# A change to a kernel

A Trainium2 kernel in raw Bass. Each change is traced through the code before it is run; then its result is given, and at the end why.

## The inputs

From the reference program:

~~~python
D_MODEL = 1024
BATCH = 1
SEQ = 512
DEPTH = 1
N_HEADS = 8
HEAD_DIM = 64
V_DIM = 2 * HEAD_DIM
QK_WIDTH = N_HEADS * 2 * HEAD_DIM
ATTN_WIDTH = N_HEADS * V_DIM
LRU_WIDTH = D_MODEL
LRU_BLOCKS = 8
LRU_BLOCK = LRU_WIDTH // LRU_BLOCKS
CONV_WIDTH = 4
LRU_C = 8.0
D_FF = 4 * D_MODEL
N_BUCKETS = 32
MAX_DISTANCE = 128
Q_BLOCK = 128
EPS = 1e-6
IN_WIDTH = 3 * QK_WIDTH // 2 * 0 + QK_WIDTH + QK_WIDTH + ATTN_WIDTH + 2 * LRU_WIDTH + 2 * D_MODEL
BRANCH_WIDTH = D_MODEL // 2
N_BRANCH = 3
CONV_WIDTH_2 = BRANCH_WIDTH
CONV_K = 3
FOX_HEADS = BRANCH_WIDTH // HEAD_DIM
SWA_HEADS = BRANCH_WIDTH // HEAD_DIM
SWA_KV_HEADS = 2
SWA_GROUP = SWA_HEADS // SWA_KV_HEADS
WINDOW = 128
BLOCK = 128
MAX_DISTANCE_2 = WINDOW
MEM_LEN = 256
X_HEADS = 4
X_HEAD_DIM = D_MODEL // X_HEADS
_FF_RAW = -(-8 * D_MODEL // 3)
D_FF_2 = -(-_FF_RAW // 256) * 256
RMS_EPS = 1e-6
NEG_INF = -1e30
_drawn_inputs = setup_inputs
def setup_inputs(seed=0):
    out = dict(first_inputs(seed))
    for name, value in second_inputs(seed + 1).items():
        if name != "x":
            out[name + "_2"] = value
    return out
def setup_inputs(seed=0):
    import zlib
    import numpy as np
    out = dict(_drawn_inputs(seed))
    spreads = {}
    factors = {'lambda_q1': 29.455,
     'lambda_k2': 2.918,
     'b_rg_a': 8.0,
     'b_rg_x': 8.0,
     'forget_bias_2': 31.384,
     'sink_2': 8.0,
     'rel_bias_2': 2.722,
     'xattn_norm_g_2': 8.0,
     'mem_norm_g_2': 5.62,
     'ffn_norm_g_2': 3.867}
    for name, (base, spread) in spreads.items():
        noise = np.random.default_rng([zlib.crc32(name.encode()), seed]).standard_normal(out[name].shape)
        drawn = base * np.exp(spread * noise) if base else spread * noise
        out[name] = jnp.asarray(drawn.astype(out[name].dtype))
    for name, factor in factors.items():
        out[name] = (out[name] * factor).astype(out[name].dtype)
    return out
~~~

## The kernel

This version passes the check below. Parts that the changes do not touch are left out, as marked.

~~~python
import math
from contextlib import ExitStack
import numpy as np
import concourse.bass as bass
from concourse import mybir
F32 = mybir.dt.float32
F32R = mybir.dt.float32r
ALU = mybir.AluOpType
ACT = mybir.ActivationFunctionType
AX = mybir.AxisListType
P = 128
S = 512
D = 1024
DC = D // P
NB = S // P
# ... lines 16 to 28 left out
PHASES = [
# ... lines 30 to 47 left out
    ("ffn_tail", 1, [8] * 12 + [6] * 8),
# ... lines 49 to 85 left out
class Causal:
    def __init__(self, parts):
        self.jobs = [(part, j) for j in range(NB) for part in range(parts)]
# ... lines 89 to 92 left out
    def queries(self, j):
        return list(range(j, NB))
class Window(Causal):
# ... lines 96 to 99 left out
    def queries(self, j):
        return [j, j + 1] if j + 1 < NB else [j]
# ... lines 102 to 112 left out
def program(nc, x, out, w, causal_rows, window_rows):
    units = Units()
    with ExitStack() as top:
# ... lines 116 to 126 left out
        S_ = Sems()
# ... lines 128 to 149 left out
        ident = sb("ident", [P, P])
# ... lines 151 to 162 left out
        SUM, NMAX, RS = sb("SUM", [P, 8]), sb("NMAX", [P, 8]), sb("RS", [P, 8])
# ... lines 164 to 176 left out
        NZC, HZC = 64, 72
        def par(name, i):
            return PARAM[:, bass.ds(column[name] + i, 1)]
        psum = [top.enter_context(nc.psum_tensor(f"bank{i}", [P, S], F32)) for i in range(8)]
        STAT, OUTB = psum[4], psum[7]
        WORK = [psum[5], psum[6]]
# ... lines 183 to 186 left out
        XTOK = sb("XTOK", [P, NB, D])
        DIAG = sb("DIAG", [P, S])
        SQT = sb("SQT", [P, D])
        SSQ = sb("SSQ", [P, NB])
# ... lines 191 to 203 left out
        def attention_memory(tag, parts, cols):
# ... lines 205 to 212 left out
            m["VH"] = sb(tag + "VH", [P, parts, NB, P], F32R)
            m["VL"] = sb(tag + "VL", [P, parts, NB, P], F32R)
# ... lines 215 to 265 left out
        MTOK = sb("MTOK", [P, MEM // P, D])
# ... lines 267 to 273 left out
        XPR = sb("XPR", [P, NB, MEM])
# ... lines 275 to 279 left out
        YG = sb("YG", [P, 2, S])
        YTOK = sb("YTOK", [P, NB, D])
# ... lines 282 to 285 left out
        XBANK = [WORK[0], WORK[1], psum[2], psum[3]]
# ... lines 287 to 295 left out
        def own_rows(part):
            return slice(64 * part, 64 * part + 64)
# ... lines 298 to 306 left out
        def _(sp):
            def load(name, it, j, pieces):
                s, c = units.use(name, it, j)
                sp.wait_ge(S_[f"unit_cut{s}"], 4 * c - 4)
                for p0, pn, k0, src, c0 in pieces:
                    kn, cn = src.shape[1], src.shape[2]
                    sp.dma_start(RAW[p0:p0 + pn, s, k0:k0 + kn, c0:c0 + cn], src).then_inc(S_[f"landed{s}"], 16)
# ... lines 314 to 317 left out
            sp.dma_start(VROWS[0:r, 0, :], w[name].rearrange("(r c) -> r c", c=P)).then_inc(S_["gain_landed"], 16)
            def load_x(half):
                sp.dma_start(XTOK[:, :, half * S:(half + 1) * S],
# ... lines 321 to 325 left out
            load("qkv", 0, 1, cols(w["w_in"], D))
            load("qkv", 0, 2, cols(w["w_in"], D * 2))
            n = 0
            for rows, side in ((ROWS_A, 0), (ROWS_B, 1)):
                at = 0
                for name, r in rows:
# ... lines 332 to 334 left out
                    sp.dma_start(VROWS[at:at + r, side, :], w[name].rearrange("(r c) -> r c", c=P)
                                 ).then_inc(S_["rows_landed"], 16)
                    at, n = at + r, n + 1
                if side:
                    for g in ("q_norm_g", "k_norm_g"):
                        for half in range(2):
                            sp.dma_start(VROWS[at:at + 1, 1, 64 * half:64 * half + 64],
# ... lines 342 to 345 left out
            for j in range(3):
                load("qkv", 1, j, cols(w["w_in"], P + D * j))
            sp.wait_ge(*once("brow_rows"))
            sp.dma_start(scr, BROW[:]).then_inc(S_["brow_then_mem"], 16)
            sp.wait_ge(S_["brow_then_mem"], 16)
            for h in range(2):
                sp.dma_start(BIAS1[:, h, :], toeplitz_of(h, 0)).then_inc(S_[f"bias_landed{h}"], 16)
            for h in range(2, HEADS):
                for j in range(3):
                    load("qkv", h, j, cols(w["w_in"], h * P + D * j))
# ... lines 356 to 359 left out
            load("first", 0, 0, cols(w["w_in"], D * 3))
            load("first", 0, 1, cols(w["w_in"], D * 4))
            for n in range(DC - 1):
                load_gates("rnn", n, 0)
                load("rnn", n, 1, cols(w["w_in"], D * 3 + (n + 1) * P))
                load("rnn", n, 2, cols(w["w_in"], D * 5 + n * P))
                load("rnn", n, 3, cols(w["w_proj_attn"], n * P))
                load("rnn", n, 4, cols(w["w_in"], D * 4 + (n + 1) * P))
            load_gates("rnn_last", DC - 1, 0)
            load("rnn_last", 0, 1, cols(w["w_in"], D * 6 - P))
            load("rnn_last", 0, 2, cols(w["w_proj_attn"], D - P))
            for e in range(DC):
                load("merge1", e, 0, cols(w["w_in"], D * 6 + e * P))
# ... lines 373 to 376 left out
            for g in range(0, 4):
                for j in range(8):
                    load("mlp", g, j, cols(w["w_up"], g * D + j * P))
                for j in range(8):
                    load("mlp", g, 8 + j, cols(w["w_down"], j * P, row=g * D))
# ... lines 382 to 402 left out
            for e in range(0, DC):
                for j in range(3):
                    load("merge2", e, j, cols(w["w_in_2"], e * P + (C_GATE + D * j)))
                load("merge2", e, 3, cols(wb, e * P))
                load("merge2", e, 4, [(64 * k, 64, 0, wb[D + 256 * k:D + 256 * k + 256, bass.ds(e * P, P)]
                                       .rearrange("(k p) n -> p k n", p=64), 0) for k in range(2)])
            for i in range(2):
                for j in range(4):
                    load("out2", i, j, cols(w["w_mix_out_2"], i * 4 * P + j * P))
                if i == 0:
                    sp.wait_ge(S_["mgc_lo"], DC)
                    sp.dma_start(MTOK[:], w["mem_2"].rearrange("(t p) d -> p t d", p=P)
                                 ).then_inc(S_["brow_then_mem"], 16)
            for h in range(0, 4):
                for j in range(2):
                    load("cross", h, j, cols(w["w_xq_2"], h * 2 * P + P * j))
                for j in range(4):
                    load("cross", h, 2 + j, cols(w["w_xkv_2"], h * 2 * P + (D * (j // 2) + P * (j % 2))))
            for i in range(2):
                for j in range(4):
                    load("xout", i, j, cols(w["w_xo_2"], i * 4 * P + j * P))
            for g in range(0, 2):
                for j in range(8):
                    load("ffn", g, 2 * j, cols(w["w_ffn_gate_2"], g * D + j * P))
                    load("ffn", g, 2 * j + 1, cols(w["w_ffn_up_2"], g * D + j * P))
                for j in range(8):
                    load("ffn", g, 16 + j, cols(w["w_ffn_down_2"], j * P, row=g * D))
            for j in range(6):
                load("ffn_tail", 0, 2 * j, cols(w["w_ffn_gate_2"], 2 * D + j * P))
# ... lines 432 to 443 stand in the diff
                pool.sem_inc(S_[f"unit_cut{s}"], 4)
                pool.sem_inc(S_[f"hi_made{s}"], 1)
            nc.gpsimd.memset(ident[:], 0.0).then_inc(once("ident_clear")[0], 1)
            nc.gpsimd.memset(ones[:], 1.0).then_inc(once("ones_made")[0], 1)
            nc.gpsimd.memset(above[:], 0.0).then_inc(once("above_clear")[0], 1)
            pool.wait_ge(*once("ident_clear"))
            nc.gpsimd.affine_select(out=ident[:], in_=ident[:], compare_op=ALU.not_equal, fill=1.0, base=0,
                                    pattern=[[-1, P]], channel_multiplier=1).then_inc(once("ident_made")[0], 1)
            pool.wait_ge(*once("above_clear"))
            nc.gpsimd.affine_select(out=above[:], in_=above[:], compare_op=ALU.is_ge, fill=MASKED, base=0,
                                    pattern=[[-1, P]], channel_multiplier=1).then_inc(once("above_made")[0], 1)
            pool.wait_ge(*once("above_made"))
            nc.gpsimd.tensor_scalar(ABOVER[:], above[:], 1.0, 1.0, ALU.mult, ALU.mult).then_inc(once("above_cut")[0], 1)
            nc.gpsimd.memset(gate[:], 0.0).then_inc(once("gate_clear")[0], 1)
            def clear_keys(tag, M, zeros):
                nc.gpsimd.memset(zeros, 0.0).then_inc(S_["zeros"], 1)
                pool.wait_ge(S_["zeros"], {"a": 1, "f": 2}[tag])
                for part in range(2):
                    rows = other_rows(part)
# ... lines 463 to 466 left out
            def clear_values():
                for half in ("VH", "VL"):
                    for part in range(2):
                        nc.gpsimd.tensor_scalar(M2[half][:, part, :, other_rows(part)],
                                                M2["QN"][:, 0, 0:S // 2].rearrange("p (j e) -> p j e", j=NB),
                                                1.0, 1.0, ALU.mult, ALU.mult).then_inc(S_["f_q_clear"], 1)
                pool.wait_ge(S_["f_q_clear"], 6)
            def cut(name, it, j):
# ... lines 475 to 482 left out
                for part in range(parts):
                    own_tiles = slice(part * k // parts, (part + 1) * k // parts)
# ... lines 485 to 494 left out
                    own.link(G.tensor_tensor(LOGT[:, 5, :], LOGT[:, 5, :], LOGT[:, 4, :], ALU.mult))
                    own.link(G.tensor_scalar(LOGT[:, 5, :], LOGT[:, 5, :], 1.0, 1 / k, ALU.mult, ALU.add))
                own.link(G.tensor_tensor(LOGT[:, 5, :], LOGT[:, 5, :], LOGT[:, 6, :], ALU.mult))
                own.link(G.tensor_scalar(LOGT[:, 2, :], LOGT[:, 2, :], 0.0, 1.0, ALU.max, ALU.mult))
                own.link(G.tensor_scalar(LOGT[:, 5, :], LOGT[:, 5, :], 2.0, 1.0, ALU.mult, ALU.mult))
                own.link(G.tensor_tensor(LOGT[:, 2, :], LOGT[:, 2, :], LOGT[:, 5, :], ALU.add))
                own.mark(G.tensor_scalar(small[:, HZC:HZC + 8], LOGT[:, 2, :], 2.0, 1.0, ALU.mult, ALU.mult))
                own.link(G.tensor_scalar(small[:, NZC:NZC + 8], LOGT[:, 2, :], -4.0, 1.0, ALU.mult, ALU.mult))
                pool.sem_inc(S_["decay_series"], 1)
            for name, it, j in units.order:
                if (name, it, j) == ("qkv", 4, 1):
                    decay_scales()
                if (name, it, j) == ("mlp", 1, 0):
                    pool.wait_ge(S_["mg_lo"], DC)
                    clear_keys("f", M2, M2["QN"][:, 0, :])
                    clear_values()
                if (name, it, j) == ("qkv", 1, 2):
                    pool.wait_ge(S_["a_qk_lo"], 4)
                if (name, it, j) == ("qkv", 2, 1):
                    pool.wait_ge(S_["a_probs"], NB)
# ... lines 515 to 520 stand in the diff
            for s in range(SLOTS):
                pe.sem_inc(S_[f"product{s}"], 1)
            def product(name, it, j, hi, lo, n=S, ready=None):
                s, c = units.use(name, it, j)
                tiles = units.tiles[name][j]
                parts = 4 if tiles == DC else 2
                pe.wait_ge(S_[f"unit_cut{s}"], 4 * c - 4 + 4 // parts)
                pe.wait_ge(S_[f"taken{s}"], c - 1)
                for k in range(tiles):
                    if k and k % (tiles // parts) == 0:
                        pe.wait_ge(S_[f"unit_cut{s}"], 4 * c - 4 + (4 // parts) * (1 + k * parts // tiles))
                    if ready:
                        ready(k)
                    mm(psum[s][:, 0:n], WH[:, s, k, :], hi(k), start=(k == 0), stop=False)
                    yield
                    mm(psum[s][:, 0:n], WH[:, s, k, :], lo(k), start=False, stop=False)
                    yield
                    last = mm(psum[s][:, 0:n], WL[:, s, k, :], hi(k), start=False, stop=(k == tiles - 1))
                    if k == tiles - 1:
# ... lines 540 to 560 left out
            def x_transposed(e):
# ... lines 562 to 565 left out
                for t in range(NB):
                    last = nc.tensor.transpose(XBANK[e % 4][:, t * P:(t + 1) * P], XTOK[:, t, e * P:(e + 1) * P],
                                               ident[:])
                last.then_inc(S_["xt_done"], 1)
            def parameters():
                pe.wait_ge(S_["rows_landed"], 16 * N_ROW_LOADS)
                pe.wait_ge(*once("gain_taken"))
                na, nb = sum(r for _, r in ROWS_A), sum(r for _, r in ROWS_B) + 2
                nc.tensor.transpose(OUTB[:, 0:na], VROWS[0:na, 0, :], ident[0:na, 0:na])
                nc.tensor.transpose(OUTB[:, 96:96 + nb], VROWS[0:nb, 1, :], ident[0:nb, 0:nb]
                                    ).then_inc(once("par_done")[0], 1)
            def bias_rows():
# ... lines 578 to 580 left out
                mm(WORK[0][0:8, :], TAB[:, 0, :], ONEHOT[:, 0:512], start=True, stop=True)
                mm(WORK[1][0:8, 0:128], TAB[:, 0, :], ONEHOT[:, 512:640], start=True, stop=True)
                mm(WORK[1][0:8, 128:512], TAB[:, 1, :], ONEHOT[:, 640:1024], start=True, stop=True
# ... lines 584 to 588 left out
            def v_transpose(tag, M, h):
# ... lines 590 to 594 left out
                for j in range(NB):
                    last = nc.tensor.transpose(OUTB[:, j * P:(j + 1) * P], M["VR"][:, j * P:(j + 1) * P], ident[:])
                last.then_inc(S_[tag + "_vt"], 1)
            def transpose_probs(tag, M, kind, h, n):
# ... lines 599 to 602 left out
                pe.wait_ge(S_[tag + "_probs"], h * NB + blocks[-1] + 1)
                for b, i in enumerate(blocks):
                    at = kind.offset(i) + (j - kind.first(i)) * P
                    last = nc.tensor.transpose(WORK[n % 2][:, b * P:(b + 1) * P], M["PR"][:, part, at:at + P],
                                               ident[:])
                last.then_inc(S_[tag + "_pt"], 1)
            def values(tag, M, kind, h, n):
# ... lines 610 to 614 left out
                for v, p in (("VH", "TH"), ("VH", "TL"), ("VL", "TH")):
                    last = mm(OUTB[:, q0:q0 + wide], M[v][:, part, j, :], M[p][:, n % 2, 0:wide],
# ... lines 617 to 620 left out
            def attend(tag, M, kind, h, steps, share, add_bias=None, stats=None, late_stat=None):
# ... lines 622 to 625 left out
                for t in range(8):
# ... lines 627 to 632 left out
                    bank = WORK[t % 2][:, 0:k1 - k0]
# ... lines 634 to 652 left out
                pe.wait_ge(S_[tag + "_v_lo"], v_cut)
                if kind is KIND_SWA:
                    pe.wait_ge(S_[tag + "_out_taken"], h + 1)
                if kind is KIND1:
                    run(steps, share[2][0])
                    if stats:
                        stats(1)
                    run(steps, share[2][1])
                else:
                    run(steps, share[2])
                for n in range(J):
                    run(steps, share[3][n] if kind is KIND_SWA else share[3])
                    values(tag, M, kind, h, n)
                    if n + 2 < J:
                        transpose_probs(tag, M, kind, h, n + 2)
                run(steps)
            def qk_stat1(h, n, side):
                pe.wait_ge(S_["a_qk_sq"], 2 * h + 1 + side)
                stat("a", n + side, halves[:], M1["SQ"][:, side, :])
# ... lines 672 to 678 stand in the diff
            queries0, keys0 = from_h("qkv", 0, 0, cut_of("n1")), from_h("qkv", 0, 1)
            for e in range(DC):
                run(queries0, 3)
                if e < 4:
                    x_transposed(e + 4)
                if e >= 3:
                    run(keys0, 3)
            run(keys0)
            pe.wait_ge(S_["n1_x"], 5)
            values0 = from_h("qkv", 0, 2)
            run(values0, 3)
            parameters()
            pe.wait_ge(S_["n1_diag"], NB)
            mm(STAT[:], ones[:], DIAG[:], start=True, stop=True).then_inc(norm_event("n1", "stat", 0)[0], 1)
            run(values0, 3)
            bias_rows()
            run(values0, 6)
            pe.wait_ge(*norm_event("n1", "std", 1))
            qk_stat1(0, 0, 0)
# ... lines 698 to 700 left out
            mm(OUTB[:], halves[:], M1["SQ"][:, 1, :], start=True, stop=True).then_inc(S_["a_stat"], 1)
# ... lines 702 to 708 left out
            mm(OUTB[:, 160:176], ones[0:1, :], SROW[0:1, 0:16], start=True, stop=True).then_inc(once("lam_done")[0], 1)
# ... lines 710 to 733 left out
            def rnn_gates(n):
# ... lines 735 to 740 left out
                for k, bank in enumerate((psum[s], WORK[0])):
# ... lines 742 to 796 left out
            for bank, (at_hi, at_lo) in ((0, (96, 64)), (1, (32, 0))):
                mm(WORK[bank][:], PLACE[:, at_hi:at_hi + P], FCH[:], start=True, stop=False)
                last = mm(WORK[bank][:], PLACE[:, at_lo:at_lo + P], FCL[:], start=False, stop=True)
# ... lines 800 to 802 left out
            def decay(h, t, part, i, bank, k0, k1):
# ... lines 804 to 807 left out
                return mm(WORK[t % 2][:, i * P:(i + 1) * P], identr[:], ABOVER[:], start=False, stop=True,
# ... lines 809 to 821 left out
            for j in range(NB):
                last = nc.tensor.transpose(OUTB[:, j * P:(j + 1) * P], M2["VR"][:, j * P:(j + 1) * P], ident[:])
# ... lines 824 to 829 left out
            for e in range(0, DC):
# ... lines 831 to 837 left out
                for k in (4, 5, 6, 7, 0, 1, 2, 3):
                    bank, y = (psum[s], YC) if k < 4 else (WORK[0], YF)
# ... lines 840 to 848 left out
            def mem_transposed(m):
# ... lines 850 to 854 left out
                for t in range(MEM // P):
                    last = nc.tensor.transpose(WORK[m % 2][:, t * P:(t + 1) * P],
                                               MTOK[:, t, m * P:(m + 1) * P], ident[:])
# ... lines 858 to 865 left out
            mm(OUTB[:, 0:MEM], ones[:], ACCM[:], start=True, stop=True).then_inc(once("mem_stat")[0], 1)
# ... lines 867 to 873 left out
            def cross_values(h):
# ... lines 875 to 879 left out
                for mb in range(2):
                    for c in range(2):
                        last = nc.tensor.transpose(OUTB[:, (2 * mb + c) * P:(2 * mb + c + 1) * P],
                                                   XV[:, c, mb * P:(mb + 1) * P], ident[:])
                last.then_inc(S_["x_vt"], 1)
            def cross(h, steps, scores_fill, turn_fill):
# ... lines 886 to 889 left out
                for i in range(NB):
# ... lines 891 to 894 left out
                    bank = WORK[i % 2][:, 0:MEM]
# ... lines 896 to 904 left out
                for mb in range(2):
                    for i in range(NB):
                        last = nc.tensor.transpose(WORK[mb][:, i * P:(i + 1) * P], XPR[:, i, mb * P:(mb + 1) * P],
                                                   ident[:])
# ... lines 909 to 912 left out
                for mb in range(2):
                    pe.wait_ge(S_["x_pt_hi"], 2 * h + mb + 1)
                    pe.wait_ge(S_["x_pt_lo"], 2 * h + mb + 3)
                    for c, bank in enumerate((OUTB, STAT)):
# ... lines 917 to 927 left out
                for rows in fronts:
                    for _k in range(3 * 6):
                        next(rows)
                        yield
            ahead = front_rows()
            cross(3, ahead, (4, 4, 4, 12), (6, 6))
            run(ahead)
            for rows in fronts:
                run(rows)
            for e in range(2, DC):
                run(from_pair("xout", e // 4, e % 4, XO))
            def ffn_group(name, g, first=False):
                wide = len(units.tiles[name]) // 2 - 4
                for j in range(2 * wide):
                    run(from_h(name, g, j, cut_of("n5") if first and j == 0 else None))
                    if first and j == 0:
                        norm_stat("n5", "n4")
                base = 16 if name == "ffn_tail" else 8 * g
                for j in range(DC):
# ... lines 947 to 961 stand in the diff
            ffn_group("ffn_tail", 0)
            pe.wait_ge(*norm_event("n6", "acc", DC + 1))
# ... lines 964 to 969 stand in the diff
            own = Chain(act, S_["act_own"])
            def norm_chunk(tag, e, parity):
                x_e = X[:, bass.ds(e, 1), :]
                A(HH[:, bass.ds(e, 1), :], x_e, ACT.Copy, scale=par(GAIN[tag], e)).then_inc(norm_event(tag, "hh", 0)[0], 1)
                act.wait_ge(*norm_event(tag, "acc", e + 1))
                A(SQS[tag][:, parity:parity + 1, :], x_e, ACT.Square).then_inc(norm_event(tag, "sq", 0)[0], 1)
            def norm_root(tag):
                act.wait_ge(*norm_event(tag, "stat", 1))
                A(STD[tag][:], STAT[:], ACT.Sqrt, bias=EPSC[:], scale=1.0 / D).then_inc(norm_event(tag, "std", 0)[0], 1)
            def rsqrt_stat(tag, n, scale, dst, bank=STAT):
                act.wait_ge(S_[tag + "_stat"], n + 1)
                A(dst, bank[:], ACT.Ln, bias=EPSC[:], scale=scale).then_inc(S_[tag + "_stat_free"], 1)
                act.wait_ge(S_[tag + "_stat_free"], n + 1)
                A(dst, dst, ACT.Exp, scale=-0.5).then_inc(S_[tag + "_root"], 1)
            def probs_hi(tag, M, kind, h, n):
                wide = len(kind.queries(kind.jobs[n][1])) * P
                act.wait_ge(S_[tag + "_pt"], h * len(kind.jobs) + n + 1)
                A(M["TH"][:, n % 2, 0:wide], WORK[n % 2][:, 0:wide], ACT.Copy).then_inc(S_[tag + "_pt_hi"], 1)
            def exps(tag, M, kind, h, v_hi, after=None):
                for t in range(8):
# ... lines 990 to 993 left out
                    if kind is KIND1:
                        A(pr, pr, ACT.Exp, bias=NMAX[:, t:t + 1], scale=-1.0, accum_out=SUM[:, t:t + 1]
                          ).then_inc(S_[tag + "_exp"], 1)
                    else:
                        A(pr, WORK[t % 2][:, 0:wide], ACT.Exp, bias=NMAX[:, t:t + 1], accum_out=SUM[:, t:t + 1]
# ... lines 999 to 1018 left out
            for e in range(DC):
                act.wait_ge(S_["xt_done"], e + 1)
                A(HH[:, e, :], XBANK[e % 4][:], ACT.Copy, scale=par(GAIN["n1"], e)
# ... lines 1022 to 1027 left out
            act.wait_ge(S_["n1_ssq"], NB)
            A(SSQ[:], SSQ[:], ACT.Sqrt, bias=EPSC[:], scale=1.0 / D).then_inc(S_["n1_scale"], 1)
            act.wait_ge(S_["n1_scale"], 2)
            for t in range(NB):
                A(DIAG[:, t * P:(t + 1) * P], ident[:], ACT.Copy, scale=SSQ[:, t:t + 1]).then_inc(S_["n1_diag"], 1)
# ... lines 1033 to 1036 left out
            own.mark(A(BROW[:, 0:512], WORK[0][0:8, :], ACT.Copy))
            A(BROW[:, 512:], WORK[1][0:8, :], ACT.Copy).then_inc(once("brow_rows")[0], 1)
# ... lines 1039 to 1041 left out
            def q_hi(tag, M):
                for part in range(2):
                    rows = own_rows(part)
                    A(M["QS"][rows, part, :], M["QN"][rows, 0, :], ACT.Copy).then_inc(S_[tag + "_qk_hi"], 1)
            def k_hi(tag, M, step):
                copy, part = step // 2, step % 2
                rows = own_rows(part)
                A(M["KH"][other_rows(part) if copy else rows, part, :], M["QN"][rows, 1, :], ACT.Copy
# ... lines 1050 to 1064 left out
            rsqrt_stat("a", 1, 1.0 / 64, M1["RQ"][:, 1, :], OUTB)
# ... lines 1066 to 1068 left out
            A(LOGT[:, 1, :], LOGT[:, 0, :], ACT.Exp, scale=-1.0).then_inc(once("decay_exp")[0], 1)
            def head1(h, last):
                def v_hi():
                    A(M1["VH"][:, 0], OUTB[:].rearrange("p (j e) -> p j e", j=NB), ACT.Copy
# ... lines 1073 to 1098 left out
                A(M1["OSH"][:], M1["SQ"][:, 2, :], ACT.Copy).then_inc(S_["a_o_sq"], 1)
            def out_hi1(h):
                act.wait_ge(S_["a_o_norm"], h + 1)
                A(AO[0][:, bass.ds(h, 1), :], M1["OR"][:].unsqueeze(1), ACT.Copy).then_inc(S_["a_o_hi"], 1)
# ... lines 1103 to 1105 left out
            def conv_hi(n):
                act.wait_ge(S_["xc_raw"], n + 1)
                A(XCH[:], XC[:], ACT.Copy).then_inc(S_["xc_hi"], 1)
# ... lines 1109 to 1113 left out
            def rnn(n, last):
# ... lines 1115 to 1119 left out
                A(RT[:], psum[s][:], ACT.Tanh, bias=small[:, bass.ds(HBA + n, 1)], scale=0.5
                  ).then_inc(S_["gate_tanh"], 1)
                A(IT[:], WORK[0][:], ACT.Tanh, bias=small[:, bass.ds(HBX + n, 1)], scale=0.5
                  ).then_inc(S_["gate_tanh"], 1)
                act.wait_ge(S_["gelu_arg"], n + 1)
                A(G2[:], G2[:], ACT.Tanh, scale=math.sqrt(2 / math.pi)).then_inc(S_["gelu_tanh"], 1)
                act.wait_ge(S_["gate_tanh"], 2 * n + 2)
                own.link(A(TT[:], RT[:], ACT.Tanh, bias=small[:, bass.ds(HZC + n, 1)],
                           scale=small[:, bass.ds(HZC + n, 1)]))
                A(RT[:], RT[:], ACT.Exp, bias=small[:, bass.ds(NZC + n, 1)], scale=small[:, bass.ds(NZC + n, 1)]
# ... lines 1130 to 1140 left out
                A(SG, GA, ACT.Tanh, scale=0.5).then_inc(S_["sg"], 1)
                act.wait_ge(S_["ro_raw"], n + 1)
                A(RO[0][:, bass.ds(n, 1), :], HS[:].unsqueeze(1), ACT.Copy).then_inc(S_["ro_hi"], 1)
# ... lines 1144 to 1146 left out
            for e in range(DC):
                s, c = units.use("merge1", e, 0)
                act.wait_ge(S_[f"taken{s}"], c)
                A(SG, GA, ACT.Tanh, scale=0.5).then_inc(S_["sg"], 1)
                act.wait_ge(S_["mg"], e + 1)
                A(AO[0][:, e, :], MG[:, e, :], ACT.Copy, scale=0.5).then_inc(S_["mg_hi"], 1)
# ... lines 1153 to 1160 left out
            def squares(g, first):
                for j in range(8):
# ... lines 1163 to 1168 left out
                    A(UH[:, j, :], SU[:, j % 2, :], ACT.Copy).then_inc(S_["u_hi"], 1)
# ... lines 1170 to 1185 left out
            A(FE[:], FA[:], ACT.Exp, scale=-1.0).then_inc(once("forget_exp")[0], 1)
# ... lines 1187 to 1196 left out
            def v_hi2(tag):
                for part in range(2):
                    cols = slice(64 * part, 64 * part + 64)
                    A(M2["VH"][:, part, :, cols], OUTB[:].rearrange("p (j e) -> p j e", j=NB)[:, :, cols], ACT.Copy
                      ).then_inc(S_[tag + "_v_hi"], 1)
            def out_hi2(tag, Y, h, first=0):
                act.wait_ge(S_[tag + "_pv"], first + h + 1)
                A(Y[0][:, bass.ds(h, 1), :], OUTB[:].unsqueeze(1), ACT.Copy).then_inc(S_[tag + "_o_hi"], 1)
# ... lines 1205 to 1208 left out
            A(FCH[:], FT[:], ACT.Copy).then_inc(once("forget_cum_hi")[0], 1)
            def yc_hi(c):
                act.wait_ge(S_["yc_raw"], c + 1)
                A(YC[0][:, bass.ds(c, 1), :], CV.unsqueeze(1), ACT.Copy).then_inc(S_["yc_hi"], 1)
# ... lines 1213 to 1234 left out
            def swa(h, last):
                def scale_probs(i):
                    act.wait_ge(S_["f_inverse"], 4 * h + i + 1)
                    at, wide = KIND_SWA.offset(i), (i + 1 - KIND_SWA.first(i)) * P
                    for part in range(2):
                        p = M2["PR"][:, part, at:at + wide]
                        last = A(p, p, ACT.Copy, scale=RS[:, 2 * i + part:2 * i + part + 1])
                    last.then_inc(S_["f_probs"], 1)
                for t in range(8):
# ... lines 1244 to 1247 left out
                    A(pr, pr, ACT.Exp, bias=NMAX[:, t:t + 1], scale=-1.0, accum_out=SUM[:, t:t + 1]
                      ).then_inc(S_["f_exp"], 1)
                    A(SEXP[:, t:t + 1], small[:, bass.ds(SINK + 4 * part + h, 1)], ACT.Exp, bias=NMAX[:, t:t + 1]
# ... lines 1251 to 1253 left out
                scale_probs(NB - 1)
# ... lines 1255 to 1267 left out
            for e in range(0, DC):
# ... lines 1269 to 1273 left out
                A(MGC[0][:, bass.ds(e, 1), :], MX[:, 0:1, :], ACT.Copy).then_inc(S_["mgc_hi"], 1)
            act.preload_act_table(ACT.Sqrt)
            def mem_chunks(e):
                for m in mem_after(e):
                    act.wait_ge(S_["mem_t"], m + 1)
                    A(MEMC[0][:, m, :], WORK[m % 2][:, 0:MEM], ACT.Copy, scale=par("mem_norm_g_2", m)
                      ).then_inc(S_["mem_hi"], 1)
                    act.wait_ge(S_["mem_acc"], m + 1)
                    A(SQM[:, m % 2, :], WORK[m % 2][:, 0:MEM], ACT.Square).then_inc(S_["mem_sq"], 1)
# ... lines 1283 to 1285 left out
            A(STDM[:], OUTB[:, 0:MEM], ACT.Sqrt, bias=EPSC[:], scale=1.0 / D).then_inc(once("mem_std")[0], 1)
            act.preload_act_table(ACT.Exp)
            def cross_cut(h):
                for j in range(2):
                    s, c = units.use("cross", h, j)
                    act.wait_ge(S_[f"taken{s}"], c)
                    A(XQC[0][:, j, :], XQ[:, j, :], ACT.Copy).then_inc(S_["x_q_hi"], 1)
# ... lines 1293 to 1295 left out
                A(XKC[0][:], XK[:], ACT.Copy).then_inc(S_["x_k_hi"], 1)
            cross_cut(0)
            def cross(h, last):
                for i in range(NB):
                    act.wait_ge(S_["x_row_max"], 4 * h + i + 1)
                    A(XPR[:, i, :], WORK[i % 2][:, 0:MEM], ACT.Exp, bias=NMAX[:, i:i + 1], accum_out=SUM[:, i:i + 1]
                      ).then_inc(S_["x_exp"], 1)
                    if i == 0:
                        act.wait_ge(S_["x_vt"], h + 1)
                        A(XVC[0][:], OUTB[:].rearrange("p (m e) -> p m e", m=2), ACT.Copy).then_inc(S_["x_v_hi"], 1)
                for mb in range(2):
                    act.wait_ge(S_["x_pt"], 2 * h + mb + 1)
                    A(XTC[0][:, mb, :], WORK[mb][:], ACT.Copy).then_inc(S_["x_pt_hi"], 1)
# ... lines 1309 to 1311 left out
                for c, bank in enumerate((OUTB, STAT)):
                    A(XO[0][:, bass.ds(2 * h + c, 1), :], bank[:].unsqueeze(1), ACT.Copy
# ... lines 1314 to 1322 left out
            def ffn_group(name, g):
                wide = len(units.tiles[name]) // 2 - 4
                base = 16 if name == "ffn_tail" else 8 * g
                for j in range(wide):
                    s, c = units.use(name, g, 2 * j)
                    act.wait_ge(S_[f"taken{s}"], c)
                    A(FGA[:, j % 2, :], FGA[:, j % 2, :], ACT.Silu).then_inc(S_["ff_silu"], 1)
                    act.wait_ge(S_["ff_raw"], base + j + 1)
                    A(FF[0][:, j, :], FUP[:, j % 2, :], ACT.Copy).then_inc(S_["ff_hi"], 1)
            ffn_group("ffn", 0)
            ffn_group("ffn", 1)
            ffn_group("ffn_tail", 0)
            act.preload_act_table(ACT.Sqrt)
            def gained(e):
                if e >= 2:
                    act.wait_ge(S_["y_t"], e - 1)
                A(YG[:, e % 2, :], X[:, e, :], ACT.Copy, scale=par("final_norm_g_2", e)).then_inc(S_["y_gained"], 1)
            for e in range(DC):
                s, c = units.use("ffn_tail", 0, 12 + e)
                act.wait_ge(S_[f"taken{s}"], c)
                if e < DC - 1:
                    gained(e)
                act.wait_ge(*norm_event("n6", "acc", max(e, 1)))
                A(SQ1[:, e % 2, :], X[:, e, :], ACT.Square).then_inc(norm_event("n6", "sq", 0)[0], 1)
            gained(DC - 1)
# ... lines 1348 to 1356 stand in the diff
            own = Chain(dve, S_["dve_own"])
            for s in range(SLOTS):
                dve.sem_inc(S_[f"taken{s}"], 1)
            for name in ("a_pt_lo", "a_out_taken", "f_pt_lo", "f_out_taken",
                         "m2_fox_taken", "x_pt_lo", "x_pt_lo", "x_out_lo", "x_out_lo"):
                dve.sem_inc(S_[name], 1)
            def take(name, it, j, op):
                s, c = units.use(name, it, j)
                dve.wait_ge(S_[f"product{s}"], c)
                ins = op(psum[s])
                ins.then_inc(S_[f"taken{s}"], 1)
                return ins
            def norm_chunk(tag, e, parity):
                dve.wait_ge(*norm_event(tag, "hh", e + 1))
                V.scalar_tensor_tensor(HL[:, bass.ds(e, 1), :], X[:, bass.ds(e, 1), :], par(GAIN[tag], e),
                                       HH[:, bass.ds(e, 1), :].bitcast(F32), ALU.mult, ALU.subtract
                                       ).then_inc(norm_event(tag, "hl", 0)[0], 1)
                dve.wait_ge(*norm_event(tag, "sq", e + 1))
                dve.wait_ge(*norm_event(tag, "acc", e + 1))
# ... lines 1376 to 1380 left out
            def probs_lo(tag, M, kind, h, n):
                wide = len(kind.queries(kind.jobs[n][1])) * P
                dve.wait_ge(S_[tag + "_pt_hi"], h * len(kind.jobs) + n + 1)
                V.tensor_tensor(M["TL"][:, n % 2, 0:wide], WORK[n % 2][:, 0:wide],
                                M["TH"][:, n % 2, 0:wide].bitcast(F32), ALU.subtract).then_inc(S_[tag + "_pt_lo"], 1)
            def softmax(tag, M, kind, h, row_max, v_lo, combine, between=None, done="_probs", second=None):
                for i in range(NB):
                    for part in range(2):
# ... lines 1389 to 1391 left out
                        row_max(t, part, i, WORK[t % 2][:, 0:wide]).then_inc(S_[tag + "_row_max"], 1)
# ... lines 1393 to 1403 left out
                combine(NB - 1).then_inc(S_[tag + done], 1)
# ... lines 1405 to 1416 left out
            for q in range(4):
                own.mark(V.tensor_copy(IND[32 * q:32 * q + 8, :], ident[32 * q:32 * q + 8, 32 * q:32 * q + 8]))
            own.link(V.tensor_copy(identr[:], ident[:]))
# ... lines 1420 to 1422 left out
            V.tensor_copy(PARAM[:, 0:8], OUTB[:, 0:8]).then_inc(once("gain_taken")[0], 1)
# ... lines 1424 to 1439 left out
            own.mark(V.tensor_copy(PARAM[:, 8:80], OUTB[:, 8:80]))
            own.link(V.tensor_copy(PARAM[:, 96:151], OUTB[:, 96:151]))
# ... lines 1442 to 1461 left out
            def scaled(dst):
                return lambda bank: V.tensor_tensor(dst, bank[:], RSTD[:], ALU.mult)
            def take_qk1(h, side):
                take("qkv", h, side, scaled(M1["QN"][:, side, :]))
# ... lines 1466 to 1481 left out
            def v_lo1():
                V.tensor_tensor(M1["VL"][:, 0], OUTB[:].rearrange("p (j e) -> p j e", j=NB),
                                M1["VH"][:, 0].bitcast(F32), ALU.subtract).then_inc(S_["a_v_lo"], 1)
            def biased_max(M, kind, t, part, i, bank, bias, bound):
                at, wide = kind.offset(i), (i + 1 - kind.first(i)) * P
                return V.tensor_tensor_reduce(out=M["PR"][:, part, at:at + wide], in0=bank, in1=bias, scale=-1.0,
                                              scalar=bound, op0=ALU.add, op1=ALU.min, accum_out=NMAX[:, t:t + 1])
# ... lines 1489 to 1511 left out
            take("qkv", 0, 2, scaled(M1["VR"][:]))
            dve.wait_ge(*once("lam_done"))
            own.mark(V.tensor_copy(small[:, SINK:SINK + 8], OUTB[:, 160:168]))
            own.mark(V.tensor_scalar(small[:, NSINK:NSINK + 8], OUTB[:, 160:168], -1.0, None, ALU.mult))
            V.tensor_copy(small[:, LAMC:LAMC + 1], OUTB[:, 168:169]).then_inc(once("lam_taken")[0], 1)
# ... lines 1517 to 1533 left out
            def head1(h, last):
# ... lines 1535 to 1562 left out
                V.tensor_copy(M1["OR"][:], OUTB[:]).then_inc(S_["a_out_taken"], 1)
                if not last:
                    take("qkv", h + 1, 2, scaled(M1["VR"][:]))
# ... lines 1566 to 1591 left out
            def rnn(n, last):
                gates = rnn_unit(n, 0)
                take(*(("first", 0, 1) if n == 0 else ("rnn", n - 1, 4)), scaled(GT[:]))
# ... lines 1595 to 1608 left out
                take(*rnn_unit(n, 1 if last else 2), scaled(GA))
# ... lines 1610 to 1633 left out
            for e in range(DC):
                take("merge1", e, 0, scaled(GA))
# ... lines 1636 to 1697 left out
            own.link(V.tensor_copy(PLACE0[:, 96:104], ident[0:8, 0:8]))
# ... lines 1699 to 1712 left out
            take(*fox_unit(0, 1), scaled(M2["QN"][:, 1, :]))
# ... lines 1714 to 1721 left out
            def v_lo2(tag):
                for part in range(2):
                    cols = slice(64 * part, 64 * part + 64)
                    V.tensor_tensor(M2["VL"][:, part, :, cols], OUTB[:].rearrange("p (j e) -> p j e", j=NB)[:, :, cols],
                                    M2["VH"][:, part, :, cols].bitcast(F32), ALU.subtract
                                    ).then_inc(S_[tag + "_v_lo"], 1)
            def out_lo2(tag, Y, h, first=0):
                dve.wait_ge(S_[tag + "_o_hi"], first + h + 1)
                V.tensor_tensor(Y[1][:, bass.ds(h, 1), :], OUTB[:].unsqueeze(1),
                                Y[0][:, bass.ds(h, 1), :].bitcast(F32), ALU.subtract
                                ).then_inc(S_[tag + "_out_taken"], 1)
            def row_max2(t, part, i, bank):
                return V.tensor_reduce(NMAX[:, t:t + 1], bank, AX.X, ALU.max, negate=True)
# ... lines 1735 to 1747 left out
            take(*fox_unit(0, 2), scaled(M2["VR"][:]))
# ... lines 1749 to 1752 left out
            own.mark(V.tensor_scalar(FLEFT[:], WORK[0][:], SIDE[:, 1:2], None, ALU.add))
            own.link(V.tensor_scalar(FRIGHT[:], WORK[1][:], SIDE[:, 0:1], None, ALU.add))
            decay_rows(0)
            take(*conv_unit(0, 0), scaled(CB))
            take(*conv_unit(0, 1), scaled(CC))
            def conv2(c, step):
# ... lines 1759 to 1764 left out
                if step == 1:
                    for back in (1, 2):
                        own.link(V.scalar_tensor_tensor(CV[:, back:], CZ[:, :S - back],
                                                        par("conv_w_2", c + 4 * (2 - back)), CV[:, back:],
# ... lines 1769 to 1776 left out
            def fox(h, last):
                following = [("swa_first", 0, j) if last else fox_unit(h + 1, j) for j in range(3)]
                def between(i):
                    if h == 0 and i == 0:
                        take(*conv_unit(0, 2), scaled(CZ))
# ... lines 1782 to 1790 left out
                take(*following[1], scaled(M2["QN"][:, 1, :]))
# ... lines 1792 to 1800 left out
                take(*following[2], scaled(M2["VR"][:]))
# ... lines 1802 to 1806 left out
            def swa(h, last):
# ... lines 1808 to 1816 left out
                def between(i):
                    if h and i == 0:
                        take(*conv_unit(h, 2), scaled(CZ))
# ... lines 1820 to 1825 left out
                    if not last and i == 2:
                        take(*conv_unit(h + 1, 0), scaled(CB))
                softmax("f", M2, KIND_SWA, h + 4, row_max_sink, None, normalise, between, done="_inverse")
                for n in range(8):
                    probs_lo("f", M2, KIND_SWA, h + 4, n)
                    if n == 3 and not last:
                        take(*conv_unit(h + 1, 1), scaled(CC))
# ... lines 1833 to 1841 left out
            for e in range(0, DC):
                for j in range(3):
                    take("merge2", e, j, scaled(GA2[:, j, :]))
# ... lines 1845 to 1847 left out
                V.tensor_tensor(SG2[:, 1, :], WORK[0][:], SG2[:, 1, :], ALU.mult).then_inc(S_["m2_fox_taken"], 1)
# ... lines 1849 to 1863 left out
            def mem_chunks(e):
                for m in mem_after(e):
                    dve.wait_ge(S_["mem_hi"], m + 1)
                    dve.wait_ge(S_["mem_sq"], m + 1)
                    V.scalar_tensor_tensor(MEMC[1][:, m, :], WORK[m % 2][:, 0:MEM], par("mem_norm_g_2", m),
# ... lines 1869 to 1896 left out
            def cross(h, last):
                for i in range(NB):
                    dve.wait_ge(S_["x_score"], 4 * h + i + 1)
                    V.tensor_reduce(NMAX[:, i:i + 1], WORK[i % 2][:, 0:MEM], AX.X, ALU.max, negate=True
                                    ).then_inc(S_["x_row_max"], 1)
                    if i == 1:
                        dve.wait_ge(S_["x_v_hi"], h + 1)
                        V.tensor_tensor(XVC[1][:], OUTB[:].rearrange("p (m e) -> p m e", m=2), XVC[0][:].bitcast(F32),
# ... lines 1905 to 1907 left out
                x_normalise(h, NB - 1)
                if not last:
                    cross_take(h + 1, "q")
                for mb in range(2):
                    dve.wait_ge(S_["x_pt_hi"], 2 * h + mb + 1)
                    V.tensor_tensor(XTC[1][:, mb, :], WORK[mb][:], XTC[0][:, mb, :].bitcast(F32), ALU.subtract
# ... lines 1914 to 1917 left out
                for c, bank in enumerate((OUTB, STAT)):
# ... lines 1919 to 1935 left out
            def ffn_group(name, g, last):
                wide = len(units.tiles[name]) // 2 - 4
                base = 16 if name == "ffn_tail" else 8 * g
# ... lines 1939 to 1942 left out
                for j in range(wide):
                    take(name, g, 2 * j, scaled(FGA[:, j % 2, :]))
                    if j:
                        lo(j - 1)
                    take(name, g, 2 * j + 1, scaled(FUP[:, j % 2, :]))
# ... lines 1948 to 1950 left out
                    V.tensor_tensor(FUP[:, j % 2, :], FUP[:, j % 2, :], FGA[:, j % 2, :], ALU.mult
                                    ).then_inc(S_["ff_raw"], 1)
                    dve.wait_ge(S_["ff_raw"], base + j + 1)
                lo(wide - 1)
                if not last:
                    for j in range(DC):
                        add_to_x(name, g, 2 * wide + j, j)
            ffn_group("ffn", 0, False)
            ffn_group("ffn", 1, False)
            ffn_group("ffn_tail", 0, True)
            norm_begin("n6", "n5")
            def out_of_bank(e):
                dve.wait_ge(S_["y_t"], e + 1)
                V.tensor_copy(YTOK[:, :, e * P:(e + 1) * P], WORK[e % 2][:].rearrange("p (t f) -> p t f", t=NB)
                              ).then_inc(S_["y_taken"], 1)
            for e in range(DC):
                add_to_x("ffn_tail", 0, 12 + e, e)
                if e:
                    out_of_bank(e - 1)
# ... lines 1970 to 1983 stand in the diff
    from concourse.bass_utils import run_bass_kernel_spmd as run
    nc = bacc.Bacc("TRN2", target_bir_lowering=False, num_devices=1)
    arrays, w = {}, {}
    def give(name, a):
        a = np.ascontiguousarray(a)
        arrays[f"in_{name}"] = a
        return nc.dram_tensor(f"in_{name}", a.shape, mybir.dt.from_np(a.dtype), kind="ExternalInput").ap()
    matrices = {"w_in", "w_rg_a", "w_rg_x", "w_proj_attn", "w_proj_rnn", "w_out", "w_up", "w_down", "rel_bias",
                "w_in_2", "w_branch_2", "w_mix_out_2", "rel_bias_2", "w_xq_2", "w_xkv_2", "w_xo_2",
                "w_ffn_gate_2", "w_ffn_up_2", "w_ffn_down_2", "mem_2", "x"}
    for name in inputs:
        a = np.asarray(inputs[name])
        w[name] = give(name, a.reshape(-1, a.shape[-1]) if name in matrices else a.reshape(-1))
    causal, window = bucket_rows()
    rows = give("causal_buckets", causal), give("window_buckets", window)
    out = nc.dram_tensor("out_0", (1, S, D), F32, kind="ExternalOutput").ap()
    program(nc, w["x"], out.rearrange("a s d -> (a s) d"), w, *rows)
    r = run(nc, [arrays], core_ids=[0])
    return r.results[0]["out_0"]
~~~

## The check

Each version is built for the chip and then run in the instruction-level simulator with its race detector on. The run must end, and the outputs must be finite and agree with the reference within bounds. A version can fail by a data race, a semaphore race, a deadlock, NaN or inf, wrong values, a read of memory that it has not written, or a refusal by the build. The simulator fills memory that was never written with NaN and refuses most reads of bytes that still belong to an earlier tile. The race detector takes semaphore waits and drains, with what follows from them, as order. Queue order serves between TensorE's matmuls and transposes, except in the row-tile case below; on another engine it does not order a compute instruction's write after an earlier compute instruction's read, whatever the distance. It also counts as data races, when nothing orders them, two engines on one PSUM bank and 32-partition quadrant, reads included; two matmuls from different row tiles of one tiling mode into one bank and quadrant; and two Pool instructions in which different Q7 cores both read or both write the same 16 partitions, the cores being counted from each operand's start partition. A wait on an engine's compute instruction covers its earlier compute instructions. Most reads of SBUF or PSUM bytes last written under another tensor's name are refused, padding included.

## Change 1, to the kernel above

~~~diff
--- before.py
+++ after.py
@@ -432,12 +432,10 @@
                 load("ffn_tail", 0, 2 * j + 1, cols(w["w_ffn_up_2"], 2 * D + j * P))
             for j in range(8):
                 load("ffn_tail", 0, 12 + j, cols(w["w_ffn_down_2"], j * P, tiles=6, row=2 * D))
-            stores = (("y_scaled_v", 1, 0, slice(0, D)), ("y_scaled_a", 1, 1, slice(0, D)), ("y_scaled_v", 2, 2, slice(0, D)),
-                      ("y_scaled_a", 2, 3, slice(S, D)), ("y_scaled_v", 3, 3, slice(0, S)))
-            for scaled, n, t, cols in stores:
+            for scaled, n, t in (("y_scaled_v", 2, 0), ("y_scaled_v", 4, 2)):
                 sp.wait_ge(S_[scaled], n)
-                sp.dma_start(out[t * P:(t + 1) * P, cols], YTOK[:, t, cols]).then_inc(S_["out_stored"], 16)
-            sp.wait_ge(S_["out_stored"], 16 * len(stores))
+                sp.dma_start(out[t * P:(t + 1) * P, :], YTOK[:, t, :]).then_inc(S_["out_stored"], 16)
+            sp.wait_ge(S_["out_stored"], 16 * NB)
         @block.gpsimd
         def _(pool):
             for s in range(SLOTS):
@@ -515,6 +513,10 @@
                 cut(name, it, j)
                 if (name, it, j) == ("qkv", 0, 2):
                     clear_keys("a", M1, M1["OR"][:])
+            pool.wait_ge(S_["y_rstd"], 1)
+            pool.wait_ge(S_["y_taken"], DC - 1)
+            nc.gpsimd.tensor_scalar(YTOK[:, 3, 0:D - P], YTOK[:, 3, 0:D - P], NMAX[:, 3:4], 1.0, ALU.mult, ALU.mult
+                                    ).then_inc(S_["y_scaled_p"], 1)
         @block.tensor
         def _(pe):
             mm = nc.tensor.matmul
@@ -672,7 +674,7 @@
             pe.wait_ge(*once("ident_made"))
             pe.wait_ge(S_["gain_landed"], 16)
             nc.tensor.transpose(OUTB[:, 0:8], VROWS[0:8, 0, :], ident[0:8, 0:8]).then_inc(once("gain_done")[0], 1)
-            for _ in range(52):
+            for _ in range(28):
                 nc.tensor.transpose(psum[0][:, 0:P], ident[:], ident[:])
             for e in range(4):
                 x_transposed(e)
@@ -947,15 +949,13 @@
                     run(from_pair(name, g, 2 * wide + j, FF, cut_pair("ff_hi", "ff_lo", base) if j == 0 else None))
                     if name == "ffn_tail" and j:
                         back(j - 1)
-                if name == "ffn_tail":
-                    back(DC - 1)
             def back(e):
                 if e >= 2:
                     pe.wait_ge(S_["y_taken"], e - 1)
                 pe.wait_ge(S_["y_gained"], e + 1)
                 for t in range(NB):
-                    last = nc.tensor.transpose(WORK[e % 2][:, t * P:(t + 1) * P], YG[:, e % 2, t * P:(t + 1) * P],
-                                               ident[:])
+                    bank = OUTB if e == DC - 1 and t % 2 else WORK[e % 2]
+                    last = nc.tensor.transpose(bank[:, t * P:(t + 1) * P], YG[:, e % 2, t * P:(t + 1) * P], ident[:])
                 last.then_inc(S_["y_t"], 1)
             ffn_group("ffn", 0, True)
             ffn_group("ffn", 1)
@@ -964,6 +964,7 @@
             for t in range(NB):
                 last = mm(STAT[:, t:t + 1], ACC1[:, t * P:(t + 1) * P], ones[:, 0:1], start=True, stop=True)
             last.then_inc(norm_event("n6", "stat", 0)[0], 1)
+            back(DC - 1)
         @block.scalar
         def _(act):
             A = nc.scalar.activation
@@ -1348,9 +1349,17 @@
             act.wait_ge(*norm_event("n6", "stat", 1))
             A(RS[:, 0:NB], STAT[:, 0:NB], ACT.Sqrt, bias=EPSC[:], scale=1.0 / D).then_inc(norm_event("n6", "std", 0)[0], 1)
             act.wait_ge(S_["y_rstd"], 1)
-            act.wait_ge(S_["y_taken"], DC)
-            for t, cols in ((1, slice(0, D)), (3, slice(S, D))):
-                A(YTOK[:, t, cols], YTOK[:, t, cols], ACT.Copy, scale=NMAX[:, t:t + 1]).then_inc(S_["y_scaled_a"], 1)
+            act.wait_ge(S_["y_taken"], DC - 1)
+            A(YTOK[:, 1, 0:D - P], YTOK[:, 1, 0:D - P], ACT.Copy, scale=NMAX[:, 1:2]).then_inc(S_["y_scaled_a"], 1)
+            act.wait_ge(S_["y_t"], DC)
+            for t in (1, 3):
+                A(YTOK[:, t, D - P:D], OUTB[:, t * P:(t + 1) * P], ACT.Copy, scale=NMAX[:, t:t + 1]
+                  ).then_inc(S_["y_scaled_a"], 1)
+            for n, t in ((2, 1), (3, 3)):
+                act.wait_ge(S_["y_scaled_a"], n)
+                if t == 3:
+                    act.wait_ge(S_["y_scaled_p"], 1)
+                act.dma_start(out[t * P:(t + 1) * P, :], YTOK[:, t, :]).then_inc(S_["out_stored"], 16)
         @block.vector
         def _(dve):
             V = nc.vector
@@ -1970,14 +1979,17 @@
                 dve.wait_ge(*norm_event("n6", "sq", e + 1))
                 dve.wait_ge(*norm_event("n6", "acc", e + 1))
                 V.tensor_tensor(ACC1[:], ACC1[:], SQ1[:, e % 2, :], ALU.add).then_inc(norm_event("n6", "acc", 0)[0], 1)
-            out_of_bank(DC - 1)
             dve.wait_ge(*norm_event("n6", "std", 1))
             V.reciprocal(NMAX[:, 0:NB], RS[:, 0:NB]).then_inc(S_["y_rstd"], 1)
             dve.wait_ge(S_["y_rstd"], 1)
-            dve.wait_ge(S_["y_taken"], DC)
-            for t, cols in ((0, slice(0, D)), (2, slice(0, D)), (3, slice(0, S))):
-                V.tensor_scalar(YTOK[:, t, cols], YTOK[:, t, cols], NMAX[:, t:t + 1], None, ALU.mult
+            dve.wait_ge(S_["y_taken"], DC - 1)
+            for t in (0, 2):
+                V.tensor_scalar(YTOK[:, t, 0:D - P], YTOK[:, t, 0:D - P], NMAX[:, t:t + 1], None, ALU.mult
                                 ).then_inc(S_["y_scaled_v"], 1)
+                if t == 0:
+                    dve.wait_ge(S_["y_t"], DC)
+                V.tensor_scalar(YTOK[:, t, D - P:D], WORK[(DC - 1) % 2][:, t * P:(t + 1) * P], NMAX[:, t:t + 1], None,
+                                ALU.mult).then_inc(S_["y_scaled_v"], 1)
 _VECTORS = {"conv_b", "b_rg_a", "b_rg_x"}
 def kernel(**inputs):
     import concourse.bacc as bacc
~~~

### Trace

1. Hunks in order.
 - SP stores: five stores, of which the two for t=3 were column-split, become two whole-row stores (t=0 on `y_scaled_v` 2, t=2 on 4). The final `out_stored` wait goes from 16*5 to 16*NB = 64.
 - Pool: after the unit loop, one in-place `tensor_scalar` on YTOK[:, 3, 0:896] with NMAX[:, 3:4], incrementing `y_scaled_p`.
 - PE head: 52 warm-up transposes into psum[0] become 28.
 - PE tail: `back(DC - 1)` leaves `ffn_group` and runs after the n6 statistic. For e=7, odd t go to OUTB (psum[7]) and even t to WORK[1] (psum[6]).
 - ACT tail: scales t=1 columns 0:896, then copies columns 896:1024 of t=1 and t=3 from OUTB, then issues two stores.
 - DVE tail: `out_of_bank(DC - 1)` removed, `y_taken` wait becomes 7, and four scalings replace three.

2. Warm-up. `nc.tensor.transpose(psum[0][:, 0:P], ident[:], ident[:])` writes a bank that the unit products later open with `start=(k == 0)`. No printed line reads the warm-up result. The waits before it, `ident_made` and `gain_landed`, are kept. Fewer trips only change time.

3. PE order around the last chunk. In `ffn_tail`, j=1..7 call `back(0)`..`back(6)`, so `y_t` reaches 7. PE then waits `norm_event("n6", "acc", DC + 1)`, writes four columns of STAT, and only then runs `back(7)`.
 Could the acc wait depend on `back(7)`? DVE at e=7 runs `add_to_x`, then `out_of_bank(6)` needing `y_t` ≥ 7, which `back(6)` gives. It then waits for the eighth n6 square. ACT at e=7 waits `taken` and acc 7, then squares. None of these needs `y_t` 8, so no cycle arises there.

4. `back(7)` itself waits `y_taken` ≥ 6 and `y_gained` ≥ 8. The sixth `y_taken` is `out_of_bank(5)`, the last reader of WORK[1]. The eighth `y_gained` is `gained(DC - 1)`, whose own wait is `y_t` ≥ 6, meaning `back(5)`, the previous reader of YG[:, 1]. Since `gained(7)` precedes ACT's n6 stat wait, PE is not held by the later ACT tail. For a middle trip, `back(4)` waits `y_taken` 3 (`out_of_bank(2)`, WORK[0]) and uses WORK[0] for all t, as before.

5. Bank choice for e=7: t=0 writes psum[6] columns 0:128, t=1 psum[7] columns 128:256, t=2 psum[6] columns 256:384, t=3 psum[7] columns 384:512. The transposes overwrite, so cleared bits in a bank cost nothing, and no unwritten column is read: DVE reads t=0 and 2 of WORK[1], ACT reads t=1 and 3 of OUTB.
 Is OUTB still being read by anyone? Its last printed readers are cross's XO copies and the matching DVE loop over `(OUTB, STAT)`. XO feeds the xout products, and X then feeds n5, the whole ffn, and the n6 sums on which PE waits, all in ACT and DVE program positions after those reads. Since a wait on an engine's compute instruction covers its earlier compute instructions, the acc 9 wait on DVE and the `y_gained` 8 wait on ACT put both sets of reads before the new writes.

6. PSUM conflicts during the tail. While PE fills psum[6] and psum[7], ACT may read STAT = psum[4], and DVE has left psum[5] because `out_of_bank(6)` comes before its last acc increment. ACT reads psum[7] only after `act.wait_ge(S_["y_t"], DC)`; DVE reads psum[6] only after its own `y_t` 8 wait at t=0, which also covers t=2. The Trainium skill's PSUM page says two engines on one bank and quadrant collide even for reads; here DVE and ACT hold different banks. PE issues nothing printed after `back(7)`.

7. Statistic path. STAT goes to `A(RS[:, 0:NB], ...Sqrt`, then `n6 std`, then `V.reciprocal(NMAX[:, 0:NB]...)`, then `y_rstd` 1. ACT, Pool and DVE all wait `y_rstd` 1 before using NMAX, DVE included, so the same-engine scalar read is covered. The removed `out_of_bank(7)` carried a `y_t` 8 wait, and that wait reappears before the psum[6] read.

8. `y_taken`: `out_of_bank` now runs for e=0..6 only, 7 increments. The remaining waits are 7 on Pool, ACT and DVE, and at most 6 on PE. No printed wait for 8 survives: both former `DC` waits were edited. Seven copies cover columns 0:896 (7*128), exactly the span `0:D - P`.

9. Coverage of YTOK before each store.
 - t=0: DVE 0:896 makes `y_scaled_v` 1, DVE 896:1024 makes it 2; SP waits 2.
 - t=2: increments 3 and 4; SP waits 4.
 - t=1: ACT 0:896 gives `y_scaled_a` 1, the OUTB copy gives 2; ACT waits 2 before its DMA.
 - t=3: Pool 0:896 gives `y_scaled_p` 1, ACT 896:1024 gives `y_scaled_a` 3; ACT waits both 3 and 1.
 Every scaled span is multiplied once by its own column of NMAX: column 3 for Pool and ACT at t=3. The last chunk is scaled straight from PSUM, so it is not scaled twice. No span is written by two tail instructions; the Pool and ACT parts of row t=3 meet at byte 3584 without overlap.

10. Is the ACT store safe from its own queue? ACT holds the DMA behind explicit semaphore waits on the activation increments, so queue order is not relied on. ACT is one of the two HWDGE issuers. A store from SBUF to `out` is plain, with no cast. The four stores touch disjoint rows of `out`.

11. Could the shared `out_stored` be met by the wrong increments? The DMA page warns that an intermediate value does not tell which bytes landed. The only printed wait is 16*NB = 64, and the total is 2*16 from SP plus 2*16 from ACT = 64, so every increment is needed. ACT does not wait on SP's stores, so SP's final wait cannot close a cycle.

12. Pool operand legality. YTOK and NMAX are SBUF, so the engine's lack of a PSUM port is not touched. All operands start at partition 0 with 128 partitions, so each core works in place on its own 16. The printed Pool calls use immediates for both scalars; this one passes a [P, 1] pointer with 1.0. The Trainium skill does not say that Pool lacks pointer scalars, and [P, 1] is an ordinary operand form of this instruction, but no printed Pool line confirms it. The wait sits after the unit loop, when all cuts are already issued, so Pool holds nobody back.

13. New name `y_scaled_p`: the semaphore holder is left out, so whether it creates names on demand is unseen; `S_[...]` is indexed by formatted strings throughout. Operand dtypes: ACT and DVE read fp32 PSUM and write fp32 SBUF, with one PSUM tensor input each.

14. Weighing. No cycle, no uncovered byte and no bank shared by two engines at once was found. The riskiest access is PE's new write and the ACT read of OUTB in the tail; it is closed by PE's acc `DC + 1` and `y_gained` waits on one side and `act.wait_ge(S_["y_t"], DC)` on the other. The pointer scalar on Pool is the remaining doubt. The forecast is that the version should pass.

Verdict before the run: it passes the check (chance of passing: 88 in 100).

### Result

The version passed the check. It also gave the right result on a Trainium2 chip.

## Why change 1 passed

A near version failed with a data race:

~~~text
PsumBankConflict: PSUM bank conflict (core 0): DVE READ(bank6) and the earlier Activation READ(bank6) both use PSUM bank 6, partitions 0-31, and nothing orders them: the earlier instruction is Activation instruction #926 and engine DVE is only synchronized with Activation instructions through #924.
Prior Instruction I-16842 : ACT Activation wait:S[y_t]>=8 out=[dt.float32@YTOK_set+1920:[[4096, 128], [1, 128]]] in=[dt.float32@bank6_set+128:[[512, 128], [1, 128]], 0, dt.float32@NMAX_set+1:[[8, 128], [1, 1]], 0] func=ActivationFunctionType.Copy  update:S[y_scaled_a]++1
[cut]
~~~

From that version to this one:

~~~diff
--- before.py
+++ after.py
@@ -955,6 +955,6 @@
                 pe.wait_ge(S_["y_gained"], e + 1)
                 for t in range(NB):
-                    last = nc.tensor.transpose(WORK[e % 2][:, t * P:(t + 1) * P], YG[:, e % 2, t * P:(t + 1) * P],
-                                               ident[:])
+                    bank = OUTB if e == DC - 1 and t % 2 else WORK[e % 2]
+                    last = nc.tensor.transpose(bank[:, t * P:(t + 1) * P], YG[:, e % 2, t * P:(t + 1) * P], ident[:])
                 last.then_inc(S_["y_t"], 1)
             ffn_group("ffn", 0, True)
@@ -1354,5 +1354,5 @@
             act.wait_ge(S_["y_t"], DC)
             for t in (1, 3):
-                A(YTOK[:, t, D - P:D], WORK[(DC - 1) % 2][:, t * P:(t + 1) * P], ACT.Copy, scale=NMAX[:, t:t + 1]
+                A(YTOK[:, t, D - P:D], OUTB[:, t * P:(t + 1) * P], ACT.Copy, scale=NMAX[:, t:t + 1]
                   ).then_inc(S_["y_scaled_a"], 1)
             for n, t in ((2, 1), (3, 3)):
~~~

The riskiest place is the last chunk, e = 7, which ACT and DVE both scale straight out of PSUM. Each waits for `y_t` to reach `DC`, so PE's transposes are finished, but nothing orders the two readers against each other. They stay apart by bank: `bank = OUTB if e == DC - 1 and t % 2 else WORK[e % 2]` sends t = 1, 3 to bank 7, which ACT reads through `OUTB`, and leaves t = 0, 2 in bank 6, which DVE reads as `WORK[(DC - 1) % 2]`.

The near version put all four in `WORK[e % 2]`, and ACT read t = 1, 3 there. Its message names ACT #926 reading `bank6_set+128` into `YTOK_set+1920` (1024 + 896, so t = 1), against a DVE read of bank 6, with DVE synchronized only through #924. Disjoint columns do not help. The deciding rule, that two engines on one bank and 32-partition quadrant must be ordered even when both read, is stated by the check, the message and the Trainium skill's PSUM page alike. That page reports such colliding reads as an error with wrong data, so the near version would likely be harmed on a chip (not run).

The reuse of bank 7 is ordered after earlier work by PE's waits on acc 9 and `y_gained` 8.

The trace in hindsight. The forecast was right. Step 6 decided it: DVE and ACT hold different banks, and reads alone can collide; step 5 gave the column and bank split. The recounts hold: 7 `y_taken` increments, 7*128 = 896 columns, byte 896*4 = 3584, and 2*16 + 2*16 = 64 for `out_stored`.

Step 5's claim about the last readers of `OUTB` rested partly on left-out lines, and step 13 could not see the semaphore holder. The result settles both for this build. It also settles step 12's doubt: Pool's `tensor_scalar` with `NMAX[:, 3:4]` built, passed and gave the right result on the chip.

To carry over. When PSUM evacuation is split between ACT and DVE, check that their unordered reads use different banks or quadrants; disjoint columns and a shared wait on PE do not separate them.
